# A change to a kernel

A Trainium2 kernel in Tile for eight cores. Each change is traced through the code before it is run; then its result is given, and at the end why.

## The inputs

From the reference program:

~~~python
D_MODEL = 1024
BATCH = 1
SEQ = 1024
DEPTH = 1
CHUNK = 64
N_META = 16
Q_BLOCK = 128
EPS = 1e-6
NEG_INF = -1e30
ROPE_BASE = 10000.0
FOX_HEADS = 8
FOX_HEAD_DIM = D_MODEL // (2 * FOX_HEADS)
FOX_WIDTH = FOX_HEADS * FOX_HEAD_DIM
MLA_HEADS = 8
MLA_NOPE_DIM = 64
MLA_ROPE_DIM = 32
MLA_V_DIM = D_MODEL // (2 * MLA_HEADS)
MLA_Q_RANK = D_MODEL // 4
MLA_KV_RANK = D_MODEL // 8
MLA_QK_DIM = MLA_NOPE_DIM + MLA_ROPE_DIM
MLA_WIDTH = MLA_HEADS * MLA_V_DIM
D_MIX = FOX_WIDTH + MLA_WIDTH
IN_SPLITS = (FOX_WIDTH, FOX_WIDTH, FOX_WIDTH, FOX_HEADS, FOX_WIDTH,
             MLA_Q_RANK, MLA_KV_RANK, MLA_ROPE_DIM, MLA_WIDTH)
D_IN = sum(IN_SPLITS)
kernel_name = "hybrid_fox_mla_parallel_heads"
_drawn_inputs = setup_float32
def setup_float32(seed: int = 0) -> dict:
    key = jax.random.key(0)
    ks = jax.random.split(key, 14)
    n = jax.random.normal
    f32 = jnp.float32
    return {
        "x": n(ks[0], (BATCH, SEQ, D_MODEL), f32),
        "meta": n(ks[1], (N_META, D_MODEL), f32),
        "norm_pre": 1.0 + 0.05 * n(ks[2], (DEPTH, D_MODEL), f32),
        "norm_post": 1.0 + 0.05 * n(ks[3], (DEPTH, D_MODEL), f32),
        "w_in": n(ks[4], (DEPTH, D_MODEL, D_IN), f32) * D_MODEL ** -0.5,
        "b_f": 2.0 + 0.5 * n(ks[5], (DEPTH, FOX_HEADS), f32),
        "q_norm": 1.0 + 0.05 * n(ks[6], (DEPTH, MLA_Q_RANK), f32),
        "w_uq": n(ks[7], (DEPTH, MLA_Q_RANK, MLA_HEADS * MLA_QK_DIM), f32) * MLA_Q_RANK ** -0.5,
        "kv_norm": 1.0 + 0.05 * n(ks[8], (DEPTH, MLA_KV_RANK), f32),
        "w_ukv": n(ks[9], (DEPTH, MLA_KV_RANK, MLA_HEADS * (MLA_NOPE_DIM + MLA_V_DIM)), f32) * MLA_KV_RANK ** -0.5,
        "w_out": n(ks[10], (DEPTH, D_MIX, D_MODEL), f32) * D_MIX ** -0.5,
    }
def setup_float32(seed=0):
    import zlib
    import numpy as np
    out = dict(_drawn_inputs(seed))
    spreads = {}
    factors = {'q_norm': 5.054, 'kv_norm': 3.14}
    for name, (base, spread) in spreads.items():
        noise = np.random.default_rng([zlib.crc32(name.encode()), seed]).standard_normal(out[name].shape)
        drawn = base * np.exp(spread * noise) if base else spread * noise
        out[name] = __import__('jax').numpy.asarray(drawn.astype(out[name].dtype))
    for name, factor in factors.items():
        out[name] = (out[name] * factor).astype(out[name].dtype)
    return out
def setup_inputs():
    return {k: jnp.asarray(v).astype(jnp.bfloat16) for k, v in setup_float32(0).items()}
~~~

## The kernel

This version passes the check below.

~~~python
import numpy as np
import ml_dtypes
from concourse import mybir
import concourse.bass as bass
from concourse.masks import make_identity
BF = mybir.dt.bfloat16
F32 = mybir.dt.float32
A = mybir.AluOpType
AF = mybir.ActivationFunctionType
X = mybir.AxisListType.X
PSUM = bass.MemoryType.PSUM
NEG = -1e30
EPS = 1e-6
def input_shard_spec():
    return {}
def _consts():
    p = np.arange(128)
    bf = ml_dtypes.bfloat16
    triS = np.where(p[None, :] > p[:, None], NEG, 0.0)
    triT = triS.T
    mlaS = np.where((p[None, :] >= 64) & (p[:, None] < 64), NEG, 0.0)
    mlaT = mlaS.T
    upper = (p[:, None] <= p[None, :])
    group = ((p[:, None] % 32) == (p[None, :] % 32))
    metacol = (p < 16)[:, None]
    cb = np.concatenate([triS, triT, mlaS, mlaT, upper, group, metacol], axis=1).astype(bf)
    pos = np.concatenate([np.arange(1024) + 16, np.minimum(p, 15)]).astype(np.float32)
    inv = np.float32(10000.0) ** (-np.arange(0, 32, 2, dtype=np.float32) / np.float32(32))
    ang = pos[:, None] * inv[None, :].astype(np.float32)
    rope = np.concatenate([np.cos(ang), np.sin(ang)], axis=1).astype(np.float32)
    return cb, rope
def kernel(tc, ins, outs):
    nc = tc.nc
    cb_np, rope_np = _consts()
    ALL = [list(range(8))]
    x = ins["x"][0]
    w_in = ins["w_in"][0].rearrange("(k p) c -> p k c", p=128)
    nc.scalar.preload_act_table_set("natural_log_exp_and_others")
    with tc.tile_pool(name="sb", bufs=1) as pool, \
            tc.tile_pool(name="rot", bufs=3) as rot, \
            tc.tile_pool(name="pp", bufs=1, space=PSUM) as pp, \
            tc.manual_schedule():
        def bank(tag, bufs, dt=F32, n=512):
            return pp.tile([128, n], dt, name=tag, tag=tag, bufs=bufs)
        def col(ap, n):
            return ap.rearrange("p (k o) -> p k o", o=1).broadcast_to([128, ap.shape[1], n])
        junkw = pool.tile([128, 512], BF, name="junkw")
        nc.vector.memset(junkw[:].bitcast(F32), 0.0)
        xT = pool.tile([128, 8, 1024], BF, name="xT")
        xTm = pool.tile([128, 8, 128], BF, name="xTm")
        g8 = pool.tile([8, 128], BF, name="g8")
        nc.sync.dma_start(out=g8[:], in_=ins["norm_pre"][0].rearrange("(k p) -> k p", p=128))
        def load_x(t0, t1):
            nc.sync.dma_start_transpose(out=xT[:, :, 128 * t0:128 * t1], in_=x[128 * t0:128 * t1, :])
        load_x(0, 1)
        ident_t = pool.tile([128, 128], BF, name="ident")
        make_identity(nc, ident_t[:])
        ident = ident_t[:]
        apid = nc.scalar.partition_id()
        dpid = nc.vector.partition_id()
        gpid = nc.gpsimd.partition_id()
        wqk_raw = pool.tile([128, 8, 128], BF, name="wqk_raw")
        wn_raw = pool.tile([128, 8, 193], BF, name="wn_raw")
        def load_w(eng, i, dst, off, n=64):
            eng.dma_start(out=dst, in_=w_in[:, :, bass.ds(i * n + off, n)])
        load_w(nc.scalar, apid, wqk_raw[:, :, 0:64], 0)
        load_w(nc.scalar, apid, wqk_raw[:, :, 64:128], 512)
        load_w(nc.scalar, apid, wn_raw[:, :, 0:64], 1024)
        load_x(1, 2)
        pid = nc.sync.partition_id()
        load_x(2, 3)
        load_w(nc.gpsimd, gpid, wn_raw[:, :, 192:193], 1536, 1)
        load_w(nc.gpsimd, gpid, wn_raw[:, :, 64:128], 1544)
        load_w(nc.gpsimd, gpid, wn_raw[:, :, 128:192], 2472)
        nc.vector.memset(xTm[:].bitcast(F32), 0.0)
        nc.sync.dma_start_transpose(out=xTm[:, :, 0:16], in_=ins["meta"][:, :])
        load_x(3, 4)
        load_x(4, 6)
        load_x(6, 8)
        wlat = pool.tile([128, 8, 416], BF, name="wlat")
        nc.sync.dma_start(out=wlat[:], in_=w_in[:, :, 2056:2472])
        cb_d = nc.inline_tensor(cb_np)
        cb = pool.tile([128, 769], BF, name="cb")
        nc.sync.dma_start(out=cb[:], in_=cb_d[:, :])
        triS, triT, mlaS, mlaT = (cb[:, 128 * n:128 * n + 128] for n in range(4))
        bfb = pool.tile([128, 1], BF, name="bfb")
        nc.sync.dma_start(out=bfb[:], in_=ins["b_f"][0:1, bass.ds(pid, 1)].partition_broadcast(128))
        norms = pool.tile([128, 3], BF, name="norms")
        nc.sync.dma_start(out=norms[:, 0:2], in_=ins["q_norm"][0].rearrange("(k p) -> p k", p=128))
        nc.sync.dma_start(out=norms[:, 2:3], in_=ins["kv_norm"][0].rearrange("(k p) -> p k", p=128))
        rope_d = nc.inline_tensor(rope_np)
        rope_own = pool.tile([128, 32], F32, name="rope_own")
        nc.sync.dma_start(out=rope_own[:], in_=rope_d[bass.ds(pid * 128, 128), :])
        rope_meta = pool.tile([128, 32], F32, name="rope_meta")
        nc.sync.dma_start(out=rope_meta[:], in_=rope_d[1024:1152, :])
        wukv = pool.tile([128, 1024], BF, name="wukv")
        nc.sync.dma_start(out=wukv[:], in_=ins["w_ukv"][0])
        wuq = pool.tile([128, 2, 768], BF, name="wuq")
        nc.sync.dma_start(out=wuq[:], in_=ins["w_uq"][0].rearrange("(k p) c -> p k c", p=128))
        wukv_own = pool.tile([128, 128], BF, name="wukv_own")
        nc.sync.dma_start(out=wukv_own[:], in_=ins["w_ukv"][0][:, bass.ds(pid * 128, 128)])
        wout = pool.tile([128, 8, 1024], BF, name="wout")
        gpost = pool.tile([128, 256], BF, name="gpost")
        xres = pool.tile([128, 4, 256], BF, name="xres")
        def late_loads():
            for n in range(2):
                nc.sync.dma_start(out=wout[64 * n:64 * n + 64, :, :],
                                  in_=ins["w_out"][0][512 * n:512 * n + 512, :].rearrange("(r p) c -> p r c", p=64))
            xv = x.rearrange("(q t) d -> t q d", q=4)
            for g in range(4):
                nc.sync.dma_start(out=gpost[32 * g:32 * g + 32, :],
                                  in_=ins["norm_post"][0, 256 * g:256 * g + 256].partition_broadcast(32))
                nc.sync.dma_start(out=xres[32 * g:32 * g + 32, :, :],
                                  in_=xv[bass.ds(pid * 32, 32), :, 256 * g:256 * g + 256])
        eps = pool.tile([128, 1], F32, name="eps")
        nc.vector.memset(eps[:], EPS)
        onec = pool.tile([128, 1], BF, name="onec")
        nc.vector.memset(onec[:], 1.0)
        one32 = pool.tile([128, 1], F32, name="one32")
        nc.vector.memset(one32[:], 1.0)
        ones9 = pool.tile([128, 9], F32, name="ones9")
        nc.vector.memset(ones9[:], 1.0)
        gps0 = pp.tile([128, 8], BF, name="gps0", tag="C", bufs=1)
        nc.tensor.transpose(gps0[:], g8[:], ident_t[0:8, 0:8])
        gpre = pool.tile([128, 8], BF, name="gpre")
        nc.vector.tensor_copy(gpre[:], gps0[:])
        metaG = pool.tile([128, 8, 128], BF, name="metaG")
        pay = pool.tile([128, 8, 322], BF, name="pay")
        qT = pool.tile([128, 1024], BF, name="qT")
        kT = pool.tile([128, 1152], BF, name="kT")
        nc.gpsimd.memset(qT[64:128, :].bitcast(F32), 0.0)
        nc.gpsimd.memset(kT[64:128, :].bitcast(F32), 0.0)
        nc.gpsimd.memset(qT[64:67, :], 1.0)
        nc.gpsimd.memset(kT[96:97, 0:1040], 1.0)
        V = pool.tile([128, 9, 65], BF, name="V")
        nc.gpsimd.memset(V[:, 0:8, 64:65], 1.0)
        ones32 = pool.tile([128, 128], F32, name="ones32")
        nc.gpsimd.memset(ones32[:], 1.0)
        ones32 = ones32[:]
        mcol = {}
        for h in ("fox", "mla"):
            mcol[h] = pool.tile([128, 8, 3], F32, name=f"mcol_{h}")
            nc.gpsimd.memset(mcol[h][:], -3e38)
        kn = pool.tile([128, 8, 97], BF, name="kn")
        nc.gpsimd.memset(kn[:, :, 96:97], 1.0)
        nc.gpsimd.tensor_tensor(metaG[:], xTm[:], col(gpre[:], 128), A.mult)
        nc.gpsimd.memset(pay[:].bitcast(F32), 0.0)
        nc.gpsimd.memset(pay[:, :, 320:321], 1.0)
        upper_t = pool.tile([128, 257], F32, name="upper_t")
        upper, group, mcolmask = upper_t[:, 0:128], upper_t[:, 128:256], upper_t[:, 256:257]
        knm = pool.tile([128, 97], BF, name="knm")
        Vm = pool.tile([128, 65], BF, name="Vm")
        kTm = pool.tile([128, 128], BF, name="kTm")
        nc.gpsimd.memset(kTm[:].bitcast(F32), 0.0)
        norm32 = pool.tile([128, 3], F32, name="norm32")
        bf32 = pool.tile([128, 1], F32, name="bf32")
        def late_setup():
            nc.gpsimd.tensor_copy(upper_t[:], cb[:, 512:769])
            for dst in (V[:, 8, 64:65], knm[:, 96:97], Vm[:, 64:65]):
                nc.gpsimd.tensor_copy(dst, mcolmask)
            nc.gpsimd.tensor_copy(norm32[:], norms[:])
            nc.gpsimd.tensor_copy(bf32[:], bfb[:])
        wn = pool.tile([128, 8, 193], BF, name="wn")
        wqk = pool.tile([128, 8, 128], BF, name="wqk")
        nc.vector.scalar_tensor_tensor(wqk[:, :, 0:64], wqk_raw[:, :, 0:64], 0.125, col(gpre[:], 64), A.mult, A.mult)
        nc.vector.tensor_tensor(wqk[:, :, 64:128], wqk_raw[:, :, 64:128], col(gpre[:], 64), A.mult)
        def fold_wn(c0, c1):
            nc.vector.tensor_tensor(wn[:, :, c0:c1], wn_raw[:, :, c0:c1], col(gpre[:], c1 - c0), A.mult)
        def warm(n, w=512):
            ps = bank("B", 2)
            for _ in range(n):
                nc.tensor.matmul(ps[:, 0:w], lhsT=junkw[:, 0:128], rhs=junkw[:, 0:w], start=True, stop=True)
        r = pool.tile([128, 9], F32, name="r")
        rh = pool.tile([128, 9], BF, name="rh")
        rl = pool.tile([128, 9], BF, name="rl")
        z = pool.tile([128, 9], F32, name="z")
        rbs = pool.tile([128, 1152], F32, name="rbs")
        ssall = bank("O", 2)
        def blk(t):
            return xTm[:] if t == 8 else xT[:, :, 128 * t:128 * t + 128]
        def rstd(dst, src, n):
            nc.scalar.activation(dst, src, AF.Ln, bias=eps[:], scale=1.0 / n)
            nc.scalar.activation(dst, dst, AF.Exp, scale=-0.5)
        sqs, qkb, natb = {}, {}, {}
        def square(t):
            sqs[t] = rot.tile([128, 8, 128], BF, name="sq", tag="sq", bufs=5)
            nc.scalar.activation(sqs[t][:], blk(t), AF.Square)
        def qk_mm(t):
            if t % 2 == 0:
                qkb[t] = bank("A", 3)
            ps, src = qkb[t - t % 2], blk(t)
            for k in range(8):
                nc.tensor.matmul(ps[:, 128 * (t % 2):128 * (t % 2) + 128], lhsT=wqk[:, k, :], rhs=src[:, k, :],
                                 start=(k == 0), stop=(k == 7))
        def ss_mm(t):
            for k in range(8):
                nc.tensor.matmul(ssall[:, t:t + 1], lhsT=sqs[t][:, k, :], rhs=onec[:], start=(k == 0), stop=(k == 7))
        def r_of(t0, n):
            rr = r[:, t0:t0 + n]
            rstd(rr, ssall[:, t0:t0 + n], 1024)
            nc.vector.tensor_copy(rh[:, t0:t0 + n], rr)
            nc.vector.tensor_tensor(rl[:, t0:t0 + n], rr, rh[:, t0:t0 + n], A.subtract)
        def nat_mm(t):
            if t % 2 == 0:
                natb[t] = bank("O", 2) if t == 8 else bank("B", 2)
            ps, src = natb[t - t % 2], blk(t)
            for k in range(8):
                nc.tensor.matmul(ps[:, 193 * (t % 2):193 * (t % 2) + 193], lhsT=src[:, k, :], rhs=wn[:, k, :],
                                 start=(k == 0), stop=(k == 7))
        def rb_mm(t0, n):
            rb = bank("C", 1)
            for u in range(n):
                j = t0 + u
                o = rb[:, 128 * u:128 * u + 128]
                nc.tensor.matmul(o, lhsT=rh[:, j:j + 1].to_broadcast([128, 128]), rhs=ident, start=True, stop=False)
                nc.tensor.matmul(o, lhsT=rl[:, j:j + 1].to_broadcast([128, 128]), rhs=ident, start=False, stop=True)
            nc.scalar.copy(rbs[:, 128 * t0:128 * (t0 + n)], rb[:, 0:128 * n])
        def evac(t0, n):
            c0, w, rr = 128 * t0, 128 * n, r[:, t0:t0 + n]
            src = natb[t0][:, 0:193 * n].rearrange("p (b c) -> p b c", b=n)
            zz = z[:, 0:1] if t0 == 8 else z[:, 1 + t0:1 + t0 + n]
            nc.vector.tensor_tensor(zz, src[:, :, 192], rr, A.mult)
            nc.vector.tensor_tensor(V[:, t0:t0 + n, 0:64], src[:, :, 0:64], col(rr, 64), A.mult)
            if t0 < 8:
                nc.vector.tensor_tensor(gates[t0 // 4][:, t0 % 4:t0 % 4 + n, :], src[:, :, 64:192], col(rr, 128), A.mult)
        def evac_qk(t0, n):
            c0, w = 128 * t0, 128 * n
            if t0 < 8:
                nc.vector.tensor_tensor(qT[0:64, c0:c0 + w], qkb[t0][0:64, 0:w], rbs[0:64, c0:c0 + w], A.mult)
            nc.vector.tensor_tensor(kT[0:64, c0:c0 + w], qkb[t0][64:128, 0:w], rbs[64:128, c0:c0 + w], A.mult)
        gates = [pool.tile([128, 4, 128], F32, name=f"gates{h}") for h in range(2)]
        gE = [pool.tile([128, 4, 128], F32, name=f"gE{h}") for h in range(2)]
        gs = [pool.tile([128, 4, 128], BF, name=f"gs{h}") for h in range(2)]
        def silu_a(h):
            nc.gpsimd.tensor_scalar(gE[h][:], gates[h][:], -1.0, 80.0, A.mult, A.min)
        def silu_b(h):
            nc.scalar.activation(gE[h][:], gE[h][:], AF.Exp)
            nc.scalar.activation(gE[h][:], gE[h][:], AF.Ln, bias=one32[:])
            nc.scalar.activation(gE[h][:], gE[h][:], AF.Exp, scale=-1.0)
            nc.gpsimd.tensor_tensor(gs[h][:], gates[h][:], gE[h][:], A.mult)
        nz = pool.tile([128, 9], F32, name="nz")
        lf = pool.tile([128, 9], F32, name="lf")
        pre = pool.tile([128, 9], F32, name="pre")
        ncum = pool.tile([128, 9], F32, name="ncum")
        n3 = pool.tile([128, 9, 3], BF, name="n3")
        def logf():
            nc.vector.tensor_scalar(z[:], z[:], bf32[:, 0:1], None, A.add)
            nc.vector.scalar_tensor_tensor(nz[:], z[:], -1.0, z[:], A.mult, A.min)
            nc.scalar.activation(nz[:], nz[:], AF.Exp)
            nc.scalar.activation(nz[:], nz[:], AF.Ln, bias=one32[:])
            nc.vector.scalar_tensor_tensor(lf[:], z[:], 0.0, nz[:], A.min, A.subtract)
            nc.vector.tensor_tensor(lf[:, 0:1], lf[:, 0:1], mcolmask, A.mult)
            nc.vector.memset(pre[:, 0:1], 0.0)
            nc.vector.tensor_tensor_scan(pre[:, 1:9], ones9[:, 0:8], lf[:, 0:8], 0.0, A.mult, A.add)
        def cum_mm():
          cps = bank("C", 1)
          nc.tensor.matmul(cps[:, 0:9], lhsT=upper, rhs=lf[:], start=True, stop=False)
          nc.tensor.matmul(cps[:, 0:9], lhsT=ones32, rhs=pre[:], start=False, stop=True)
          nc.vector.tensor_scalar(ncum[:], cps[:, 0:9], -1.0, None, A.mult)
          nc.vector.tensor_tensor(ncum[:, 0:1], ncum[:, 0:1], mcolmask, A.mult)
          for s in range(3):
              nc.vector.tensor_copy(n3[:, :, s], ncum[:])
              if s < 2:
                  nc.vector.tensor_tensor(ncum[:], ncum[:], n3[:, :, s], A.subtract)
        def cum_rows():
            for c in range(3):
                tiles = range(4 * c, min(9, 4 * c + 4))
                cr = bank("B", 2) if c < 2 else bank("C", 1)
                for u, j in enumerate(tiles):
                    src = 0 if j == 8 else j + 1
                    nc.tensor.matmul(cr[0:3, 128 * u:128 * u + 128], lhsT=n3[:, src, :], rhs=ident, start=True, stop=True)
                nn = 128 * len(tiles)
                if c == 0:
                    nc.scalar.copy(kT[64:67, 512 * c:512 * c + nn], cr[0:3, 0:nn])
                else:
                    nc.vector.tensor_copy(kT[64:67, 512 * c:512 * c + nn], cr[0:3, 0:nn])
        ownG = pool.tile([128, 8, 128], BF, name="ownG")
        rown = pool.tile([128, 1], F32, name="rown")
        qn = pool.tile([128, 8, 96], BF, name="qn")
        rp = pool.tile([128, 8, 64], F32, name="rp")
        e = pool.tile([128, 8, 322], BF, name="e")
        ems_t = [pool.tile([128, 8, 32], BF, name=f"em{p}") for p in range(4)]
        ygs_t = [pool.tile([128, 8, 256], BF, name=f"yg{p}") for p in range(4)]
        chan = {}
        def send(dst, src, **kw):
            cc, sems = chan["cc"], chan["sems"]
            sem = sems.pop(0)
            inc = cc.remote_dma_broadcast_einops(dst, src, remote_sem=sem, **kw)
            cc.wait_inc(sem, inc, acquire=[dst])
        def rope(dst, src, tab, nh, scl, eng=None):
            eng = eng or nc.vector
            c = tab[:, 0:16].rearrange("p (o f) -> p o f", o=1).broadcast_to([128, nh, 16])
            s = tab[:, 16:32].rearrange("p (o f) -> p o f", o=1).broadcast_to([128, nh, 16])
            tmp = rot.tile([128, nh, 64], F32, name="rp", tag=f"rp{nh}", bufs=2)
            for o, (xs, t) in enumerate((((0, 16), c), ((16, 32), s), ((0, 16), s), ((16, 32), c))):
                if scl is None:
                    eng.tensor_tensor(tmp[:, :, 16 * o:16 * o + 16], src[:, :, xs[0]:xs[1]], t, A.mult)
                else:
                    eng.scalar_tensor_tensor(tmp[:, :, 16 * o:16 * o + 16], src[:, :, xs[0]:xs[1]], scl, t, A.mult, A.mult)
            eng.tensor_tensor(dst[:, :, 0:16], tmp[:, :, 0:16], tmp[:, :, 16:32], A.subtract)
            eng.tensor_tensor(dst[:, :, 16:32], tmp[:, :, 32:48], tmp[:, :, 48:64], A.add)
        latb = {}
        ro, rm = rown[:], r[:, 8:9]
        cl = pool.tile([128, 416], BF, name="cl")
        clm = pool.tile([128, 160], BF, name="clm")
        junk = pool.tile([128, 256], F32, name="junk")
        s2 = pool.tile([128, 3], F32, name="s2")
        rs2 = pool.tile([128, 3], F32, name="rs2")
        cT = pool.tile([128, 512], BF, name="cT")
        kr1 = pool.tile([128, 1, 32], BF, name="kr1")
        qr = pool.tile([128, 8, 32], F32, name="qr")
        def mla_lat():
            nc.vector.tensor_copy(rown[:], r[:, bass.ds(dpid, 1)])
            lat = bank("A", 3)
            for k in range(8):
                nc.tensor.matmul(lat[:, 0:416], lhsT=ownG[:, k, :], rhs=wlat[:, k, :], start=(k == 0), stop=(k == 7))
            latm = bank("O", 2)
            for k in range(8):
                nc.tensor.matmul(latm[:, 0:160], lhsT=metaG[:, k, :], rhs=wlat[:, k, 256:416], start=(k == 0), stop=(k == 7))
            nc.vector.tensor_scalar(cl[:], lat[:, 0:416], ro, None, A.mult)
            nc.vector.tensor_scalar(clm[:], latm[:, 0:160], rm, None, A.mult)
            nc.scalar.activation(junk[:], cl[:, 0:256], AF.Square, accum_out=s2[:, 0:1])
            nc.scalar.activation(junk[:, 0:128], cl[:, 256:384], AF.Square, accum_out=s2[:, 1:2])
            nc.scalar.activation(junk[:, 0:128], clm[:, 0:128], AF.Square, accum_out=s2[:, 2:3])
            rstd(rs2[:, 0:1], s2[:, 0:1], 256)
            rstd(rs2[:, 1:3], s2[:, 1:3], 128)
        def mla_tp():
            tp = bank("B", 2, BF, 1024)
            for n in range(3):
                nc.tensor.transpose(tp[:, 128 * n:128 * n + 128], cl[:, 128 * n:128 * n + 128], ident)
            nc.tensor.transpose(tp[:, 384:512], clm[:, 0:128], ident)
            nc.vector.tensor_scalar(cT[:, 0:128], tp[:, 0:128], norm32[:, 0:1], None, A.mult)
            nc.vector.tensor_scalar(cT[:, 128:256], tp[:, 128:256], norm32[:, 1:2], None, A.mult)
            nc.vector.tensor_scalar(cT[:, 256:512], tp[:, 256:512], norm32[:, 2:3], None, A.mult)
            rope(kr1[:], cl[:, 384:416].rearrange("p (o f) -> p o f", o=1), rope_own[:], 1, None, nc.gpsimd)
            nc.gpsimd.tensor_copy(kn[:, :, 64:96], kr1[:].broadcast_to([128, 8, 32]))
            rope(knm[:, 64:96].rearrange("p (o f) -> p o f", o=1), clm[:, 128:160].rearrange("p (o f) -> p o f", o=1),
                 rope_meta[:], 1, None, nc.gpsimd)
        def mla_q(n):
            qp = bank("A", 3)
            for k in range(2):
                nc.tensor.matmul(qp[:, 0:384], lhsT=cT[:, 128 * k:128 * k + 128], rhs=wuq[:, k, 384 * n:384 * n + 384],
                                 start=(k == 0), stop=(k == 1))
            v = qp[:, 0:384].rearrange("p (h c) -> p h c", h=4)
            nc.scalar.activation(qr[:, 4 * n:4 * n + 4, :], v[:, :, 64:96], AF.Copy, scale=rs2[:, 0:1])
            nc.scalar.activation(qn[:, 4 * n:4 * n + 4, 0:64], v[:, :, 0:64], AF.Copy, scale=rs2[:, 0:1])
            if n == 1:
                rope(qn[:, :, 64:96], qr[:], rope_own[:], 8, None)
        def mla_kv(n):
            kvp = bank("A", 3)
            nc.tensor.matmul(kvp[:], lhsT=cT[:, 256:384], rhs=wukv[:, 512 * n:512 * n + 512], start=True, stop=True)
            v = kvp[:].rearrange("p (h c) -> p h c", h=4)
            if n == 0:
                nc.scalar.activation(kn[:, 0:4, 0:64], v[:, :, 0:64], AF.Copy, scale=rs2[:, 1:2])
                nc.scalar.activation(pay[:, 0:4, 256:320], v[:, :, 64:128], AF.Copy, scale=rs2[:, 1:2])
            else:
                nc.vector.tensor_scalar(kn[:, 4:8, 0:64], v[:, :, 0:64], rs2[:, 1:2], None, A.mult)
                nc.vector.tensor_scalar(pay[:, 4:8, 256:320], v[:, :, 64:128], rs2[:, 1:2], None, A.mult)
        def mla_kvm():
            kvm = bank("C", 1)
            nc.tensor.matmul(kvm[:, 0:128], lhsT=cT[:, 384:512], rhs=wukv_own[:], start=True, stop=True)
            nc.scalar.activation(knm[:, 0:64], kvm[:, 0:64], AF.Copy, scale=rs2[:, 2:3])
            nc.scalar.activation(Vm[:, 0:64], kvm[:, 64:128], AF.Copy, scale=rs2[:, 2:3])
        def mla_tk():
            tk = bank("B", 2, BF, 1024)
            for hh in range(8):
                nc.tensor.transpose(tk[0:97, 128 * hh:128 * hh + 128], kn[:, hh, :], ident)
            nc.scalar.copy(pay[0:97, :, 128:256], tk[0:97, :].rearrange("p (h c) -> p h c", h=8))
        def mla_tm():
            tm = bank("C", 1, BF, 1024)
            nc.tensor.transpose(tm[0:97, 0:128], knm[:], ident)
            nc.scalar.copy(kTm[0:97, :], tm[0:97, 0:128])
        def mla_tq():
            tq = bank("B", 2, BF, 1024)
            for hh in range(8):
                nc.tensor.transpose(tq[0:96, 128 * hh:128 * hh + 128], qn[:, hh, :], ident)
            nc.vector.tensor_copy(pay[0:96, :, 0:128], tq[0:96, :].rearrange("p (h c) -> p h c", h=8))
        def mla_send():
            send(e[:], pay[:], rearrange="R P S F -> S P R F")
        def q_of(h, i, rows):
            return qT[0:rows, 128 * i:128 * i + 128] if h == "fox" else e[0:rows, i, 0:128]
        def k_of(h, j, rows):
            if h == "fox":
                return kT[0:rows, 128 * j:128 * j + 128]
            return kTm[0:rows, :] if j == 8 else e[0:rows, j, 128:256]
        def v_of(h, j):
            if h == "fox":
                return V[:, j, :]
            return Vm[:] if j == 8 else e[:, j, 256:321]
        def kspan(h, j0, j1, rows):
            if h == "fox":
                return kT[0:rows, 128 * j0:128 * j1].rearrange("p (j c) -> p j c", c=128)
            return e[0:rows, j0:j1, 128:256]
        def max_meta(h):
            ps = bank("B", 2)
            for i in range(8):
                nc.tensor.matmul(ps[:, 16 * i:16 * i + 16], lhsT=q_of(h, i, 128), rhs=k_of(h, 8, 128)[:, 0:16],
                                 start=True, stop=True)
            nc.vector.tensor_reduce(mcol[h][:, :, 2], ps[:, 0:128].rearrange("p (i c) -> p i c", i=8), axis=X, op=A.max)
        def max_block(h, i):
            for c in range(i // 4 + 1):
                j0, j1 = 4 * c, min(i + 1, 4 * c + 4)
                n = 128 * (j1 - j0)
                ps = bank("B", 2)
                last = j1 == i + 1
                nc.tensor.matmul(ps[:, 0:n], lhsT=q_of(h, i, 128), rhs=kspan(h, j0, j1, 128), start=True, stop=not last)
                if last:
                    nc.tensor.matmul(ps[:, n - 128:n], lhsT=ident, rhs=triS if h == "fox" else mlaS, start=False, stop=True)
                nc.vector.tensor_reduce(mcol[h][:, i, c:c + 1], ps[:, 0:n], axis=X, op=A.max)
            if i % 2:
                m1 = rot.tile([128, 2], F32, name="m1", tag="m1")
                nc.vector.tensor_reduce(m1[:], mcol[h][:, i - 1:i + 1, :], axis=X, op=A.max)
                mb = rot.tile([128, 2], BF, name="mb", tag="mb")
                nc.vector.tensor_scalar(mb[:], m1[:], -1.0, None, A.mult)
                mbs[h, i // 2] = mb
        mbs = {}
        def max_rows(h, p):
            mb = mbs[h, p]
            ps = bank("C", 1)
            for u in range(2):
                nc.tensor.matmul(ps[:, 128 * u:128 * u + 128], lhsT=mb[:, u:u + 1].to_broadcast([128, 128]), rhs=ident,
                                 start=True, stop=True)
            if h == "fox":
                nc.scalar.copy(qT[96:97, 256 * p:256 * p + 256], ps[96:97, 0:256])
            else:
                nc.scalar.copy(e[96:97, 2 * p:2 * p + 2, 0:128], ps[96:97, 0:256].rearrange("p (j c) -> p j c", c=128))
        mix = pool.tile([128, 8, 128], BF, name="mix")
        Obank = {}
        finished = set()
        pend = []
        def finish_block(h, i):
            O = Obank.pop((h, i))
            finished.add((h, i))
            rc = rot.tile([128, 1], F32, name="rc", tag="rc")
            nc.vector.reciprocal(rc[:], O[:, 64:65])
            o0 = 0 if h == "fox" else 64
            nc.vector.scalar_tensor_tensor(mix[:, i, o0:o0 + 64], O[:, 0:64], rc[:, 0:1], gs[i // 4][:, i % 4, o0:o0 + 64], A.mult, A.mult)
        def flush():
            P, grp = pend.pop(0)
            for u, (h, i, j) in enumerate(grp):
                if j == 8:
                    Obank[h, i] = bank("O", 2)[:, 0:65]
                nc.tensor.matmul(Obank[h, i], lhsT=P[:, 128 * u:128 * u + 128], rhs=v_of(h, j),
                                 start=(j == 8), stop=(j == i))
                if j == i:
                    finish_block(h, i)
        def soft_group(grp):
            ps = bank("A", 3)
            for u, (h, i, j) in enumerate(grp):
                o = ps[:, 128 * u:128 * u + 128]
                diag = j == i
                nc.tensor.matmul(o, lhsT=k_of(h, j, 128), rhs=q_of(h, i, 128), start=True, stop=not diag)
                if diag:
                    nc.tensor.matmul(o, lhsT=ident, rhs=triT if h == "fox" else mlaT, start=False, stop=True)
            P = rot.tile([128, 512], BF, name="P", tag="P", bufs=4)
            n = 128 * len(grp)
            nc.scalar.activation(P[:, 0:n], ps[:, 0:n], AF.Exp, scale=1.0 if grp[0][0] == "fox" else 96.0 ** -0.5)
            pend.append((P, grp))
            if len(pend) > 2:
                flush()
        def groups(h, i0, i1):
            tiles = [(h, i, j) for i in range(i0, i1) for j in [8] + list(range(i + 1))]
            return [tiles[n:n + 4] for n in range(0, len(tiles), 4)]
        yw = outs[0][0]
        def piece(p):
            tp2 = bank("B", 2, BF, 1024)
            for u in range(2):
                nc.tensor.transpose(tp2[:, 128 * u:128 * u + 128], mix[:, 2 * p + u, :], ident)
            mt = rot.tile([128, 8, 32], BF, name="mt", tag="mt", bufs=4)
            nc.vector.tensor_copy(mt[:].rearrange("p s f -> p (s f)"), tp2[:, 0:256])
            em = ems_t[p]
            send(em[:], mt[:], rearrange="R P S F -> S P R F")
            return em
        def outproj(p, em):
            yp = bank("A", 3)
            for rr_ in range(8):
                for g in range(4):
                    nc.tensor.matmul(yp[32 * g:32 * g + 32, 0:256], lhsT=em[:, rr_, :], rhs=wout[:, rr_, 256 * g:256 * g + 256],
                                     start=(rr_ == 0), stop=(rr_ == 7), tile_position=(0, 32 * g))
            js = rot.tile([128, 256], F32, name="js", tag="js", bufs=2)
            s1 = rot.tile([128, 1], F32, name="s1", tag="s1", bufs=2)
            nc.scalar.activation(js[:], yp[:, 0:256], AF.Square, accum_out=s1[:])
            gps = bank("C", 1)
            nc.tensor.matmul(gps[:, 0:1], lhsT=group, rhs=s1[:], start=True, stop=True)
            r1 = rot.tile([128, 1], F32, name="r1", tag="r1", bufs=2)
            rstd(r1[:], gps[:, 0:1], 1024)
            t1 = rot.tile([128, 256], F32, name="t1", tag="t1", bufs=2)
            nc.vector.scalar_tensor_tensor(t1[:], yp[:, 0:256], r1[:, 0:1], gpost[:], A.mult, A.mult)
            yo = rot.tile([128, 256], BF, name="yo", tag="yo", bufs=4)
            nc.vector.tensor_tensor(yo[:], t1[:], xres[:, p, :], A.add)
            yg = ygs_t[p]
            send(yg[:], yo[:], repeat="R p f -> S p R f")
            for g in range(4):
                dst = yw[256 * p:256 * p + 256, 256 * g:256 * g + 256].rearrange("(r t) f -> t r f", r=8)
                nc.sync.dma_start(out=dst, in_=yg[32 * g:32 * g + 32, :, :])
        warm(8)
        square(0)
        qk_mm(0)
        warm(2)
        square(1)
        qk_mm(1)
        ss_mm(0)
        ss_mm(1)
        fold_wn(0, 64)
        fold_wn(64, 128)
        warm(2)
        square(2)
        r_of(0, 2)
        qk_mm(2)
        fold_wn(128, 193)
        nat_mm(0)
        nat_mm(1)
        rb_mm(0, 2)
        square(3)
        qk_mm(3)
        ss_mm(2)
        square(8)
        evac(0, 2)
        evac_qk(0, 2)
        ss_mm(3)
        r_of(2, 2)
        square(4)
        nat_mm(2)
        nat_mm(3)
        ss_mm(8)
        rb_mm(2, 2)
        square(5)
        r_of(8, 1)
        evac(2, 2)
        evac_qk(2, 2)
        silu_a(0)
        square(6)
        nc.vector.tensor_tensor(ownG[:], xT[:, :, bass.ds(dpid * 128, 128)], col(gpre[:], 128), A.mult)
        square(7)
        nat_mm(8)
        qk_mm(8)
        qk_mm(4)
        qk_mm(5)
        ss_mm(4)
        ss_mm(5)
        rb_mm(8, 1)
        evac(8, 1)
        evac_qk(8, 1)
        ss_mm(6)
        ss_mm(7)
        r_of(4, 4)
        mla_lat()
        nat_mm(4)
        nat_mm(5)
        rb_mm(4, 4)
        late_setup()
        mla_tp()
        silu_b(0)
        evac(4, 2)
        evac_qk(4, 2)
        nat_mm(6)
        nat_mm(7)
        evac(6, 2)
        logf()
        silu_a(1)
        qk_mm(6)
        mla_q(0)
        mla_q(1)
        qk_mm(7)
        evac_qk(6, 2)
        cum_mm()
        mla_kv(0)
        mla_kv(1)
        mla_kvm()
        cum_rows()
        mla_tk()
        mla_tm()
        max_meta("fox")
        max_block("fox", 0)
        max_block("fox", 1)
        outs_all = [e[:]] + [t[:] for t in ems_t] + [t[:] for t in ygs_t]
        with tc.collective(replica_groups=ALL, shared_outs=outs_all, sems=9) as cc:
            chan["cc"], chan["sems"] = cc, list(cc.sems)
            mla_tq()
            mla_send()
            late_loads()
            max_block("fox", 2)
            max_block("fox", 3)
            max_rows("fox", 0)
            silu_b(1)
            ems = {}
            outd = []
            clock = [0]
            when = {}
            def advance():
                clock[0] += 1
                q = len(ems)
                if q < 4 and ("mla", 2 * q + 1) in finished:
                    ems[q] = piece(q)
                    when[q] = clock[0]
                q = len(outd)
                if q in ems and clock[0] - when[q] >= 4:
                    outproj(q, ems[q])
                    outd.append(0)
            todo = []
            for step in range(8):
                h, p = ("fox", "mla")[step // 4], step % 4
                todo += [(h, i, j) for i in (2 * p, 2 * p + 1) for j in [8] + list(range(i + 1))]
                grps = []
                while len(todo) >= 4:
                    grps.append(todo[:4])
                    todo = todo[4:]
                blocks = []
                if step + 2 < 8:
                    h2, p2 = ("fox", "mla")[(step + 2) // 4], (step + 2) % 4
                    blocks = [(h2, 2 * p2), (h2, 2 * p2 + 1)]
                if step == 2:
                    max_meta("mla")
                for n in range(max(len(grps), len(blocks) + 1)):
                    if n < len(grps):
                        soft_group(grps[n])
                    if n == 0 and step + 1 < 8:
                        max_rows(("fox", "mla")[(step + 1) // 4], (step + 1) % 4)
                    if n > 0 and n - 1 < len(blocks):
                        max_block(*blocks[n - 1])
                    advance()
            while pend:
                flush()
            advance()
            while len(outd) < 4:
                outproj(len(outd), ems[len(outd)])
                outd.append(0)
~~~

## The check

Each version is built for the chip and then run in the instruction-level simulator with its race detector on. The run must end, and the outputs must be finite and agree with the reference within bounds. A version can fail by a data race, a semaphore race, a deadlock, NaN or inf, wrong values, a read of memory that it has not written, or a refusal by the build. The simulator fills memory that was never written with NaN and refuses most reads of bytes that still belong to an earlier tile. Tile gives a tile its slot at its first write; tiles of one tag take their slots in the order in which the code first writes them, while other ready work may be reordered; a deadlock over slots is found when the kernel is built.

## Change 1, to the kernel above

~~~diff
--- before.py
+++ after.py
@@ -68,13 +68,13 @@
         load_w(nc.scalar, apid, wn_raw[:, :, 0:64], 1024)
         load_x(1, 2)
         pid = nc.sync.partition_id()
+        load_w(nc.gpsimd, gpid, wn_raw[:, :, 64:65], 1536, 1)
         load_x(2, 3)
-        load_w(nc.gpsimd, gpid, wn_raw[:, :, 192:193], 1536, 1)
-        load_w(nc.gpsimd, gpid, wn_raw[:, :, 64:128], 1544)
-        load_w(nc.gpsimd, gpid, wn_raw[:, :, 128:192], 2472)
+        load_x(3, 4)
+        load_w(nc.sync, pid, wn_raw[:, :, 65:129], 1544)
+        load_w(nc.sync, pid, wn_raw[:, :, 129:193], 2472)
         nc.vector.memset(xTm[:].bitcast(F32), 0.0)
         nc.sync.dma_start_transpose(out=xTm[:, :, 0:16], in_=ins["meta"][:, :])
-        load_x(3, 4)
         load_x(4, 6)
         load_x(6, 8)
         wlat = pool.tile([128, 8, 416], BF, name="wlat")
@@ -154,12 +154,15 @@
         nc.gpsimd.memset(kTm[:].bitcast(F32), 0.0)
         norm32 = pool.tile([128, 3], F32, name="norm32")
         bf32 = pool.tile([128, 1], F32, name="bf32")
+        negm = pool.tile([128, 9], F32, name="negm")
+        nc.gpsimd.memset(negm[:, 1:9], -1.0)
         def late_setup():
             nc.gpsimd.tensor_copy(upper_t[:], cb[:, 512:769])
             for dst in (V[:, 8, 64:65], knm[:, 96:97], Vm[:, 64:65]):
                 nc.gpsimd.tensor_copy(dst, mcolmask)
             nc.gpsimd.tensor_copy(norm32[:], norms[:])
             nc.gpsimd.tensor_copy(bf32[:], bfb[:])
+            nc.gpsimd.tensor_scalar(negm[:, 0:1], mcolmask, -1.0, None, A.mult)
         wn = pool.tile([128, 8, 193], BF, name="wn")
         wqk = pool.tile([128, 8, 128], BF, name="wqk")
         nc.vector.scalar_tensor_tensor(wqk[:, :, 0:64], wqk_raw[:, :, 0:64], 0.125, col(gpre[:], 64), A.mult, A.mult)
@@ -182,9 +185,12 @@
             nc.scalar.activation(dst, src, AF.Ln, bias=eps[:], scale=1.0 / n)
             nc.scalar.activation(dst, dst, AF.Exp, scale=-0.5)
         sqs, qkb, natb = {}, {}, {}
-        def square(t):
-            sqs[t] = rot.tile([128, 8, 128], BF, name="sq", tag="sq", bufs=5)
-            nc.scalar.activation(sqs[t][:], blk(t), AF.Square)
+        def square(t, dve=False):
+            sqs[t] = rot.tile([128, 8, 128], BF, name="sq", tag="sq", bufs=6)
+            if dve:
+                nc.vector.tensor_tensor(sqs[t][:], blk(t), blk(t), A.mult)
+            else:
+                nc.scalar.activation(sqs[t][:], blk(t), AF.Square)
         def qk_mm(t):
             if t % 2 == 0:
                 qkb[t] = bank("A", 3)
@@ -200,13 +206,17 @@
             rstd(rr, ssall[:, t0:t0 + n], 1024)
             nc.vector.tensor_copy(rh[:, t0:t0 + n], rr)
             nc.vector.tensor_tensor(rl[:, t0:t0 + n], rr, rh[:, t0:t0 + n], A.subtract)
-        def nat_mm(t):
-            if t % 2 == 0:
+        def nat_mm(t, c0, c1):
+            if t % 2 == 0 and c0 == 0:
                 natb[t] = bank("O", 2) if t == 8 else bank("B", 2)
-            ps, src = natb[t - t % 2], blk(t)
+            ps, src, o = natb[t - t % 2], blk(t), 193 * (t % 2)
             for k in range(8):
-                nc.tensor.matmul(ps[:, 193 * (t % 2):193 * (t % 2) + 193], lhsT=src[:, k, :], rhs=wn[:, k, :],
+                nc.tensor.matmul(ps[:, o + c0:o + c1], lhsT=src[:, k, :], rhs=wn[:, k, c0:c1],
                                  start=(k == 0), stop=(k == 7))
+        def natv(t):
+            nat_mm(t, 0, 65)
+        def natg(t):
+            nat_mm(t, 65, 193)
         def rb_mm(t0, n):
             rb = bank("C", 1)
             for u in range(n):
@@ -215,14 +225,16 @@
                 nc.tensor.matmul(o, lhsT=rh[:, j:j + 1].to_broadcast([128, 128]), rhs=ident, start=True, stop=False)
                 nc.tensor.matmul(o, lhsT=rl[:, j:j + 1].to_broadcast([128, 128]), rhs=ident, start=False, stop=True)
             nc.scalar.copy(rbs[:, 128 * t0:128 * (t0 + n)], rb[:, 0:128 * n])
-        def evac(t0, n):
-            c0, w, rr = 128 * t0, 128 * n, r[:, t0:t0 + n]
+        def evac_z(t0, n):
             src = natb[t0][:, 0:193 * n].rearrange("p (b c) -> p b c", b=n)
             zz = z[:, 0:1] if t0 == 8 else z[:, 1 + t0:1 + t0 + n]
-            nc.vector.tensor_tensor(zz, src[:, :, 192], rr, A.mult)
+            nc.vector.tensor_tensor(zz, src[:, :, 64], r[:, t0:t0 + n], A.mult)
+        def evac(t0, n):
+            rr = r[:, t0:t0 + n]
+            src = natb[t0][:, 0:193 * n].rearrange("p (b c) -> p b c", b=n)
             nc.vector.tensor_tensor(V[:, t0:t0 + n, 0:64], src[:, :, 0:64], col(rr, 64), A.mult)
             if t0 < 8:
-                nc.vector.tensor_tensor(gates[t0 // 4][:, t0 % 4:t0 % 4 + n, :], src[:, :, 64:192], col(rr, 128), A.mult)
+                nc.vector.tensor_tensor(gates[t0 // 4][:, t0 % 4:t0 % 4 + n, :], src[:, :, 65:193], col(rr, 128), A.mult)
         def evac_qk(t0, n):
             c0, w = 128 * t0, 128 * n
             if t0 < 8:
@@ -256,12 +268,11 @@
           cps = bank("C", 1)
           nc.tensor.matmul(cps[:, 0:9], lhsT=upper, rhs=lf[:], start=True, stop=False)
           nc.tensor.matmul(cps[:, 0:9], lhsT=ones32, rhs=pre[:], start=False, stop=True)
-          nc.vector.tensor_scalar(ncum[:], cps[:, 0:9], -1.0, None, A.mult)
-          nc.vector.tensor_tensor(ncum[:, 0:1], ncum[:, 0:1], mcolmask, A.mult)
-          for s in range(3):
-              nc.vector.tensor_copy(n3[:, :, s], ncum[:])
-              if s < 2:
-                  nc.vector.tensor_tensor(ncum[:], ncum[:], n3[:, :, s], A.subtract)
+          nc.vector.tensor_tensor(n3[:, :, 0], cps[:, 0:9], negm[:], A.mult)
+          nc.vector.tensor_tensor(ncum[:], cps[:, 0:9], negm[:], A.mult)
+          nc.vector.tensor_tensor(n3[:, :, 1], ncum[:], n3[:, :, 0], A.subtract)
+          nc.vector.tensor_tensor(ncum[:], ncum[:], n3[:, :, 0], A.subtract)
+          nc.vector.tensor_tensor(n3[:, :, 2], ncum[:], n3[:, :, 1], A.subtract)
         def cum_rows():
             for c in range(3):
                 tiles = range(4 * c, min(9, 4 * c + 4))
@@ -325,7 +336,7 @@
             rstd(rs2[:, 0:1], s2[:, 0:1], 256)
             rstd(rs2[:, 1:3], s2[:, 1:3], 128)
         def mla_tp():
-            tp = bank("B", 2, BF, 1024)
+            tp = bank("O", 2, BF, 1024)
             for n in range(3):
                 nc.tensor.transpose(tp[:, 128 * n:128 * n + 128], cl[:, 128 * n:128 * n + 128], ident)
             nc.tensor.transpose(tp[:, 384:512], clm[:, 0:128], ident)
@@ -408,10 +419,8 @@
                     nc.tensor.matmul(ps[:, n - 128:n], lhsT=ident, rhs=triS if h == "fox" else mlaS, start=False, stop=True)
                 nc.vector.tensor_reduce(mcol[h][:, i, c:c + 1], ps[:, 0:n], axis=X, op=A.max)
             if i % 2:
-                m1 = rot.tile([128, 2], F32, name="m1", tag="m1")
-                nc.vector.tensor_reduce(m1[:], mcol[h][:, i - 1:i + 1, :], axis=X, op=A.max)
                 mb = rot.tile([128, 2], BF, name="mb", tag="mb")
-                nc.vector.tensor_scalar(mb[:], m1[:], -1.0, None, A.mult)
+                nc.vector.tensor_reduce(mb[:], mcol[h][:, i - 1:i + 1, :], axis=X, op=A.max, negate=True)
                 mbs[h, i // 2] = mb
         mbs = {}
         def max_rows(h, p):
@@ -471,7 +480,9 @@
             em = ems_t[p]
             send(em[:], mt[:], rearrange="R P S F -> S P R F")
             return em
-        def outproj(p, em):
+        ypb = {}
+        def outproj_a(p):
+            em = ems[p]
             yp = bank("A", 3)
             for rr_ in range(8):
                 for g in range(4):
@@ -480,6 +491,9 @@
             js = rot.tile([128, 256], F32, name="js", tag="js", bufs=2)
             s1 = rot.tile([128, 1], F32, name="s1", tag="s1", bufs=2)
             nc.scalar.activation(js[:], yp[:, 0:256], AF.Square, accum_out=s1[:])
+            ypb[p] = yp, s1
+        def outproj_b(p):
+            yp, s1 = ypb.pop(p)
             gps = bank("C", 1)
             nc.tensor.matmul(gps[:, 0:1], lhsT=group, rhs=s1[:], start=True, stop=True)
             r1 = rot.tile([128, 1], F32, name="r1", tag="r1", bufs=2)
@@ -496,80 +510,92 @@
         warm(8)
         square(0)
         qk_mm(0)
-        warm(2)
+        warm(1)
         square(1)
         qk_mm(1)
+        fold_wn(0, 65)
         ss_mm(0)
         ss_mm(1)
-        fold_wn(0, 64)
-        fold_wn(64, 128)
-        warm(2)
+        natv(0)
+        natv(1)
         square(2)
         r_of(0, 2)
         qk_mm(2)
-        fold_wn(128, 193)
-        nat_mm(0)
-        nat_mm(1)
-        rb_mm(0, 2)
+        natv(2)
         square(3)
         qk_mm(3)
+        natv(3)
+        fold_wn(65, 129)
+        fold_wn(129, 193)
+        square(8, True)
         ss_mm(2)
-        square(8)
+        ss_mm(3)
+        r_of(2, 2)
+        natg(0)
+        natg(1)
+        rb_mm(0, 2)
+        square(4)
+        square(5, True)
+        evac_z(0, 2)
         evac(0, 2)
         evac_qk(0, 2)
-        ss_mm(3)
-        r_of(2, 2)
-        square(4)
-        nat_mm(2)
-        nat_mm(3)
+        natg(2)
+        natg(3)
+        rb_mm(2, 2)
         ss_mm(8)
-        rb_mm(2, 2)
-        square(5)
         r_of(8, 1)
+        qk_mm(8)
+        natv(8)
+        square(6)
+        square(7, True)
+        evac_z(2, 2)
         evac(2, 2)
         evac_qk(2, 2)
         silu_a(0)
-        square(6)
-        nc.vector.tensor_tensor(ownG[:], xT[:, :, bass.ds(dpid * 128, 128)], col(gpre[:], 128), A.mult)
-        square(7)
-        nat_mm(8)
-        qk_mm(8)
         qk_mm(4)
+        natv(4)
         qk_mm(5)
+        natv(5)
         ss_mm(4)
         ss_mm(5)
         rb_mm(8, 1)
+        nc.vector.tensor_tensor(ownG[:], xT[:, :, bass.ds(dpid * 128, 128)], col(gpre[:], 128), A.mult)
+        natv(6)
+        natv(7)
+        ss_mm(6)
+        ss_mm(7)
+        late_setup()
+        r_of(4, 4)
+        evac_z(8, 1)
         evac(8, 1)
         evac_qk(8, 1)
-        ss_mm(6)
-        ss_mm(7)
-        r_of(4, 4)
+        evac_z(4, 2)
+        evac_z(6, 2)
         mla_lat()
-        nat_mm(4)
-        nat_mm(5)
+        logf()
+        natg(4)
+        natg(5)
         rb_mm(4, 4)
-        late_setup()
+        cum_mm()
         mla_tp()
-        silu_b(0)
         evac(4, 2)
         evac_qk(4, 2)
-        nat_mm(6)
-        nat_mm(7)
-        evac(6, 2)
-        logf()
-        silu_a(1)
         qk_mm(6)
+        qk_mm(7)
+        natg(6)
+        natg(7)
         mla_q(0)
         mla_q(1)
-        qk_mm(7)
+        evac(6, 2)
         evac_qk(6, 2)
-        cum_mm()
+        silu_a(1)
         mla_kv(0)
         mla_kv(1)
         mla_kvm()
         cum_rows()
         mla_tk()
         mla_tm()
+        silu_b(0)
         max_meta("fox")
         max_block("fox", 0)
         max_block("fox", 1)
@@ -584,7 +610,7 @@
             max_rows("fox", 0)
             silu_b(1)
             ems = {}
-            outd = []
+            outd, opened = [], {}
             clock = [0]
             when = {}
             def advance():
@@ -593,10 +619,13 @@
                 if q < 4 and ("mla", 2 * q + 1) in finished:
                     ems[q] = piece(q)
                     when[q] = clock[0]
-                q = len(outd)
-                if q in ems and clock[0] - when[q] >= 4:
-                    outproj(q, ems[q])
-                    outd.append(0)
+                for q in range(4):
+                    if q in ems and q not in opened and clock[0] - when[q] >= 3:
+                        outproj_a(q)
+                        opened[q] = clock[0]
+                    elif q in opened and q not in outd and clock[0] - opened[q] >= 3:
+                        outproj_b(q)
+                        outd.append(q)
             todo = []
             for step in range(8):
                 h, p = ("fox", "mla")[step // 4], step % 4
@@ -611,17 +640,26 @@
                     blocks = [(h2, 2 * p2), (h2, 2 * p2 + 1)]
                 if step == 2:
                     max_meta("mla")
-                for n in range(max(len(grps), len(blocks) + 1)):
-                    if n < len(grps):
-                        soft_group(grps[n])
-                    if n == 0 and step + 1 < 8:
-                        max_rows(("fox", "mla")[(step + 1) // 4], (step + 1) % 4)
-                    if n > 0 and n - 1 < len(blocks):
-                        max_block(*blocks[n - 1])
+                rows = [("R", (("fox", "mla")[(step + 1) // 4], (step + 1) % 4))] if step + 1 < 8 else []
+                seq = [("G", g) for g in grps[:1]] + [("M", m) for m in blocks[:1]] + [("G", g) for g in grps[1:2]] + rows
+                seq += [("G", g) for g in grps[2:3]] + [("M", m) for m in blocks[1:]] + [("G", g) for g in grps[3:]]
+                for kind, arg in seq:
+                    if kind == "G":
+                        soft_group(arg)
+                    elif kind == "M":
+                        max_block(*arg)
+                    else:
+                        max_rows(*arg)
                     advance()
             while pend:
                 flush()
             advance()
-            while len(outd) < 4:
-                outproj(len(outd), ems[len(outd)])
-                outd.append(0)
+            for q in range(4):
+                if q not in opened:
+                    outproj_a(q)
+                    if q == 3 and 2 not in outd:
+                        outproj_b(2)
+                        outd.append(2)
+            for q in range(4):
+                if q not in outd:
+                    outproj_b(q)
~~~

### Trace

1. The diff in order.
 - Loads: the forget column goes to `wn_raw` column 64 and the two gates to 65:129 and 129:193, the gates on the sync queue with `pid`; `load_x(3, 4)` moves earlier.
 - `negm` [128, 9] F32 is new.
 - `square` gains a VectorE form; tag "sq" has 6 buffers.
 - `nat_mm` splits into `natv` (0:65) and `natg` (65:193); `evac_z` splits off `evac`.
 - `cum_mm` forms `n3` with `negm`.
 - `mla_tp` takes tag "O" instead of "B".
 - `max_block` reduces into bf16 `mb` with `negate=True`.
 - `outproj` splits into `_a` (holds `yp`, `s1`) and `_b`.
 - The prologue is reordered; the main loop uses `seq`; the tail is new.

2. Loads. `pid = nc.sync.partition_id()` stands above `load_w(nc.sync, pid, ...)`. Columns 0:64, 64, 65:129 and 129:193 cover 193. `fold_wn(0, 65)`, `(65, 129)` and `(129, 193)` write all of `wn`; the first precedes `natv(0)`, the other two precede `natg(0)`. Column 65 starts at byte 130, a multiple of 2, so bf16 is aligned. The evacuation reads 64 for z and 65:193 for the gates, in the old gate order. Values agree.

3. `negm`: columns 1:9 are memset and column 0 is written in `late_setup()` from `mcolmask`. `late_setup()` stands before `logf()` and `cum_mm()`, so `bf32`, `mcolmask`, `upper` and `negm` are all written before their readers. Each product has one PSUM operand and one SBUF operand, which VectorE accepts. n3[0] = bf16(c), ncum = c - n3[0], n3[1] is the same difference rounded, n3[2] is the rest: the same three-part split as before.

4. Does a `natg` start wipe `natv` results? `natv(0)` ends its eight matmuls before `natv(1)` starts, and `natg(0)` starts only after both are complete. The Trainium skill's page on PSUM says that a start clears bits over the bank, not data; no later matmul accumulates on 0:65. For t=4, `evac_z(4, 2)` reads column 64 before `natg(4)` writes 65:193 of that bank; these are one tile in one bank, so Tile orders them. `natb[8]` has only 0:65 written, and `evac(8, 1)` skips the gates by `if t0 < 8`. No unwritten column is read.

5. Slots of tag "B" (2). `natb[0]` and `natb[2]` follow the two warm tiles. `natb[4]` at `natv(4)` needs `natb[0]`: `evac(0, 2)` is earlier. `natb[6]` at `natv(6)` needs `natb[2]`: `evac(2, 2)` is earlier. From then until `evac(4, 2)` both are held; the code between uses "C", "A" and "O" only, which is what moving `tp` to "O" serves. `cum_rows` takes B after `evac(6, 2)`. Every release lies before its taker.

6. Tag "O" (2): `ssall` and `natb[8]`. `latm` is third; the last reader of `ssall` is `r_of(4, 4)`, before `mla_lat()`. `tp` is fourth; `evac_z(8, 1)` and `evac(8, 1)` precede it. Tag "A" (3): qkb[0], qkb[2], qkb[8], qkb[4], lat, qkb[6], q0, q1, kv0. Even in strict turns qkb[4] follows `evac_qk(0, 2)`, lat follows `evac_qk(2, 2)`, qkb[6] follows `evac_qk(8, 1)`, q0 follows `evac_qk(4, 2)`, and kv0 follows `evac_qk(6, 2)`. Tag "C" is read out inside each helper.

7. Tag "sq": write order 0, 1, 2, 3, 8, 4, 5, 6, 7. The seventh (5) reuses tile 0's slot after `ss_mm(0)`, 6 follows `ss_mm(1)`, 7 follows `ss_mm(2)`. The added buffer is 2 KiB per partition, small growth. z and r: the five `evac_z` calls fill nine columns before `logf()`, each after its `r_of`; r is complete before `rown` reads it at a register offset. `rb_mm` precedes each `evac_qk`.

8. `max_block`: input [128, 2, 3], output [128, 2], maximum negated and rounded once to bf16, equal to the former route through `m1`. Would a low-precision check refuse it? Maximum adds nothing up, so no sum is held in bf16; the builder's code is not printed, and a small doubt stays.

9. `seq`. At step 0 the rows ask for `mbs["fox", 1]`, made by `max_block("fox", 3)` before the loop. At step 3 the rows ask for mla 0, made at step 2 after `max_meta("mla")`. Step 6 asks for mla 3, made at step 5. Each max over a block precedes the `max_rows` that writes its row 96, and a step's groups need only rows written at least one step earlier. The slices `[:1]`, `[1:2]`, `[2:3]`, `[3:]` cover all groups. "mb" has three buffers, with at most two live.

10. Clock by hand. Tiles per step are 5, 9, 13, 17, twice; groups with carry are 1, 2, 3, 5, 1, 2, 3, 5. Advances are 4, 5, 6, 8, 4, 5, 4, 5 = 41. A group is flushed when the second after it is issued. mla block 1 ends in group 13, block 3 in 15, block 5 in 18, block 7 in 22.
 - Clock 33 (G15): piece 0. Clock 36 (G17): piece 1, `outproj_a(0)`.
 - Clock 39 (G20): piece 2, `outproj_b(0)`, `outproj_a(1)`.
 - Clock 42, after the flushes: piece 3, `outproj_b(1)`, `outproj_a(2)`.
 - Tail: `outproj_a(3)`, `outproj_b(2)`, `outproj_b(3)`.
 At most two are open, so "s1" and "js" with 2 buffers suffice. Each q runs once; sends number 1 + 4 + 4 = 9, equal to `sems=9`.

11. Does the held `yp` of piece 0 block "A"? Between `outproj_a(0)` and `outproj_b(0)` stand G18, G19 and G20, three tiles against two other slots. If slots went in strict turn, G20 would want `yp`'s slot before its last reader, and PE would stop for ever. Tile takes slots from a free pool: G18's tile is finished by its Exp, coded before G20, so G20 has a slot. Under that rule it closes. For piece 1 only G21 and G22 intervene; `yp` of 2 and 3 fit in three slots.

12. VectorE squares read bf16 twice from the same address, so both inputs start in one quadrant. `silu_a(0)` follows `evac(2, 2)`, `silu_a(1)` follows `evac(6, 2)`, and `silu_b(0)` still precedes every `finish_block`. The transposing DMAs all stay on sync.

13. Weighing: no certain fault found. The riskiest new access is `yp` kept across three soft groups, closed by the free-slot allocation and G18's Exp; a deadlock there is the main alternative, then a refusal of the bf16 negated reduce. The forecast is a pass.

Verdict before the run: it passes the check (chance of passing: 80 in 100).

### Result

The version passed the check.

## Why change 1 passed

A near version deadlocked:

~~~text
concourse.bass_interp.DeadlockException: Deadlock detected!
Tile B_649 (needed by I-650, InstMatmult from kernel.py::341) is waiting for a slot of tag 'B' (without tag= or offset=, a tile's tag is its name) of pool 'pp' (bufs=2); all of that tag's slots are held by B_484, B_530.
If the tiles on a line above must be live at the same time, raise bufs= for their tag or give some of them another tag.
Core 0, ins I-651, InstMatmult from kernel.py::341 deadlocked waiting for instruction I-650, InstMatmult from kernel.py::341 to start in instruction I-651
[cut]
~~~

From that version to this one:

~~~diff
--- before.py
+++ after.py
@@ -337,5 +337,5 @@
             rstd(rs2[:, 1:3], s2[:, 1:3], 128)
         def mla_tp():
-            tp = bank("B", 2, BF, 1024)
+            tp = bank("O", 2, BF, 1024)
             for n in range(3):
                 nc.tensor.transpose(tp[:, 128 * n:128 * n + 128], cl[:, 128 * n:128 * n + 128], ident)
~~~

The tightest place is tag "B", which has two slots. The prologue now takes them for `natb[0]`, `natb[2]`, `natb[4]` and `natb[6]`. `natv(4)` and `natv(6)` open the last two before `mla_tp()`, and their final readers, `evac(4, 2)` and `evac(6, 2)`, stand after it. So both slots are held when `mla_tp()` runs.

The near version wrote `tp = bank("B", 2, BF, 1024)` there. Its message says a tile needed by a matmult waits for tag 'B' while "all of that tag's slots are held by B_484, B_530". Line 341 is the transpose in `mla_tp()`, so the waiting tile is `tp`; by the order of first writes the holders are `natb[4]` and `natb[6]`. PE, in order, would stop at the first transpose; `natg(4)` precedes it but `natg(6)` follows it, and `evac(6, 2)` needs `natg(6)`. The second slot cannot come free, and `evac(4, 2)`, on VectorE, stands behind the three `cT` instructions that read `tp`, so the first cannot either.

`bank("O", 2, BF, 1024)` breaks the cycle: `ssall` ended at `r_of(4, 4)` and `natb[8]` at `evac(8, 1)`, both before `mla_lat()`. `latm` takes one of those slots and `tp` the other.

The rule is from the message and the stated slot rule: under `tc.manual_schedule()`, a tile whose slot is freed only by code behind it on the waiting engines never starts. Found while building, the deadlock leaves no program.

On a chip. No chip run of this version is shown, and a pass in the simulator leaves that open.

The trace in hindsight. The forecast was right. Step 5 decided it: it saw that `natb[4]` and `natb[6]` hold both "B" slots until the evacuations and that moving `tp` to "O" serves this; step 6 closed the "O" side.

Step 9's "at most two live" for "mb" holds: before the loop `max_block("fox", 3)` writes pair 1's `mb` while pair 0's still waits for `max_rows("fox", 0)`. Inside the loop `seq` puts each step's rows before its second block, so at most one is live there.

Step 8's doubt about the negated bf16 reduce is settled by the pass. Step 11 rested on the free-pool slot rule; the pass fits it.

To carry over. When a prologue is reordered so that PSUM tiles stay open longer, list for every later tile of that tag that finds all of the tag's slots held the last reader of each, and check that at least one of them stands before the new tile's first write on the engines that would wait.
